# A change to a kernel

A Trainium2 kernel in raw Bass. Each change is traced through the code before it is run; then its result is given, and at the end why.

## The inputs

From the reference program:

~~~python
D_MODEL = 1024
BATCH = 1
SEQ = 512
DEPTH = 2
D_MLSTM = D_MODEL
N_MLSTM_HEADS = 4
MLSTM_HEAD_DIM = D_MLSTM // N_MLSTM_HEADS
D_CONV = D_MODEL
N_CONV_GROUPS = 8
D_MIX = D_MLSTM + D_CONV
D_IN_PROJ = 2 * D_MLSTM + 2 * D_CONV
MLSTM_CONV_K = 4
CONFORMER_CONV_K = 31
CHUNK = 128
D_FF = 4 * D_MODEL
N_ADA = 6
EPS = 1e-6
DEPTH_2 = 1
HEAD_DIM = 64
A_HEADS = 8
A_KV_HEADS = 2
IDX_HEADS = 8
IDX_DIM = 64
TOPK_MAX = 256
B_HEADS = 8
B_KV_HEADS = 2
WINDOW = 128
Q_BLOCK = 128
D_FF_2 = 4 * D_MODEL
ROPE_THETA = 10000.0
RMS_EPS = 1e-6
LN_EPS = 1e-6
A_Q = A_HEADS * HEAD_DIM
A_KV = A_KV_HEADS * HEAD_DIM
IDX_Q = IDX_HEADS * IDX_DIM
B_Q = B_HEADS * HEAD_DIM
B_KV = B_KV_HEADS * HEAD_DIM
SPLIT_SIZES = (A_Q, A_KV, A_KV, IDX_Q, IDX_DIM, IDX_HEADS, B_Q, B_KV, B_KV, D_MODEL, D_MODEL)
D_IN = sum(SPLIT_SIZES)
_drawn_inputs = setup_inputs
def setup_inputs(seed=0):
    out = dict(first_inputs(seed))
    for name, value in second_inputs(seed + 1).items():
        if name != "x":
            out[name + "_2"] = value
    return out
def setup_inputs(seed=0):
    import zlib
    import numpy as np
    out = dict(_drawn_inputs(seed))
    spreads = {}
    factors = {'b_conv_m': 4.332,
     'g_mh': 3.299,
     'b_dw': 3.629,
     'b_cn': 6.398,
     'attn_norm_w_2': 5.682,
     'idx_k_norm_w_2': 8.0,
     'idx_k_norm_b_2': 8.0,
     'sinks_2': 33.28,
     'mlp_norm_w_2': 3.331,
     'final_norm_w_2': 8.011}
    for name, (base, spread) in spreads.items():
        noise = np.random.default_rng([zlib.crc32(name.encode()), seed]).standard_normal(out[name].shape)
        drawn = base * np.exp(spread * noise) if base else spread * noise
        out[name] = __import__('jax').numpy.asarray(drawn.astype(out[name].dtype))
    for name, factor in factors.items():
        out[name] = (out[name] * factor).astype(out[name].dtype)
    return out
~~~

## The kernel

This version passes the check below. Parts that the changes do not touch are left out, as marked.

~~~python
from contextlib import ExitStack
import numpy as np
import concourse.bass as bass
from concourse import mybir
ALU = mybir.AluOpType
ACT = mybir.ActivationFunctionType
F32 = mybir.dt.float32
F32R = mybir.dt.float32r
P = 128
T = 512
D = 1024
NT = D // P
LAYERS = 2
HEADS = 4
BLK = T // P
# ... lines 16 to 35 left out
ADA_FIRST, ADA_GLU, ADA_UNITS, ADA_GROUP = 4, 8, 12, 3
# ... lines 37 to 40 left out
    def __init__(self, sem, layer=0, group=0):
        self.sem, self.layer, self.group = sem, layer, group
class Place:
    def __init__(self, layer=0, group=None):
        self.layer, self.group = layer, group
    def value(self, signal, n):
        v = n
        if signal.layer:
            v = self.layer * signal.layer + v
        if signal.group and self.group is not None:
            v = self.group * signal.group + v
        return v
class Steps:
    def __init__(self, eng, sem):
        self.eng, self.sem, self.n, self.loops, self.began = eng, sem, 0, [], []
# ... lines 56 to 59 left out
    def wait(self, n=None):
        v = self.n if n is None else n
        for register, per in self.loops:
            v = register * per + v
        self.eng.wait_ge(self.sem, v)
# ... lines 65 to 169 left out
def program(nc, w, out):
    ctx = ExitStack()
    with ctx:
# ... lines 173 to 180 left out
        SA, SB_, SC, SD = 0, SLOT, 2 * SLOT, 3 * SLOT
        SE = SD + NT * AROW
        SF = SE + NT * XROW
        SG, SH = SF + SLOT, SF + 2 * SLOT
# ... lines 185 to 208 left out
        mod = [sb(f"mod{l}", [P, 48]) for l in range(LAYERS)]
# ... lines 210 to 225 left out
        PM = [ps(f"side{i}") for i in range(4)]
        rb = PM[2][:]
        x_rows = region_f[:, SA:SA + BLK * D].rearrange("p (s d) -> p s d", s=BLK)
        c_rows = va[0:NT, 0, 0:P]
# ... lines 230 to 238 left out
        FIRST_RAW = [SG, SC, SD, SE]
        vtok = region_f[:, SF:SF + BLK * D].rearrange("p (s c) -> p s c", s=BLK)
# ... lines 241 to 267 left out
        out_rows = region_f[:, SC:SC + BLK * D].rearrange("p (s d) -> p s d", s=BLK)
# ... lines 269 to 287 left out
        x_loaded = Signal(sem("x_loaded"))
        c_loaded = Signal(sem("c_loaded"))
        first_loaded = [Signal(sem(f"first_ada_loaded{k}")) for k in range(ADA_FIRST)]
# ... lines 291 to 298 left out
        ada_cols = Signal(sem("ada_columns"), 0, ADA_GROUP)
# ... lines 300 to 303 left out
        r_ready = Signal(sem("rstd_ready"), 4)
        x_ready = Signal(sem("x_ready"), 16)
# ... lines 306 to 336 left out
        root_ready = Signal(sem("root_ready"), 4)
        r_small = Signal(sem("token_rstd_ready"), 4)
# ... lines 339 to 402 left out
        dve_sem = sem("vector_steps")
# ... lines 404 to 414 left out
        def square(m, t):
            return tile(SH if m == 1 else SF, t)
        def wait(eng, place, signal, n):
            eng.wait_ge(signal.sem, place.value(signal, n))
        def settled(eng):
            eng.sem_inc(passed, 1)
        def wait_loaded(eng, place, i):
            wait(eng, place, loaded[chunk_slot(i)], 16 * (i // RING + 1))
        def wait_used(eng, place, plan, i):
            counted = plan.used[i + 1] if i >= 0 else 2 * (i + 1)
            wait(eng, place, done, USED_FIRST + counted)
        def wait_done(eng, place, plan, o):
            wait(eng, place, done, USED_FIRST + plan.tile[o])
        def wait_taken(eng, place, o):
            wait(eng, place, taken[o % 4], o // 4 + 2)
        def wait_bank(eng, place, o):
            wait(eng, place, taken[o % 4], o // 4 + 1)
        def bank(o):
            return PB[o % 4]
        block = ctx.enter_context(nc.Block())
        @block.sync
        def _(sp):
            place = Place()
            def rows_of(ap):
                return ap.rearrange("(k p) c -> p k c", p=P)
            def load(plan, i, src, dst=None):
                wait_used(sp, place, plan, i - RING)
                settled(sp)
                slot = ring_f[:, chunk_slot(i), :, :]
                sp.dma_start(slot if dst is None else dst(slot), src).then_inc(loaded[chunk_slot(i)].sem, 16)
            def load_pair(plan, i, matrix, row, col, between=None):
                for kh in range(2):
                    load(plan, i + kh, rows_of(matrix(row + kh * KC * P, col)))
                    if kh == 0 and between is not None:
                        between()
            def load_ada(layer, columns, k, slot=SG):
                for b in range(2):
                    wait(sp, place, (ada_used, ada_summed)[b], k + 1)
                    settled(sp)
                    src = w["w_ada"][layer, b * 4 * P:(b + 1) * 4 * P, columns]
                    sp.dma_start(ada_raw(slot, b), rows_of(src)).then_inc(ada_loaded[b].sem, 16)
            def unit_cols(unit):
                return slice(unit * T, (unit + 1) * T)
            def load_group(plan, i0, first, second, g, k_ada=None):
                def group_ada(n):
                    if k_ada is not None:
                        load_ada(1, bass.ds(g * (ADA_GROUP * T) + n * T, T), k_ada + n)
                for p in range(4):
                    load_pair(plan, i0 + 2 * p, lambda r, c: first(r, c), 0, g * D + p * CW)
                    if p == 1:
                        group_ada(0)
                for p in range(4):
                    load_pair(plan, i0 + 8 + 2 * p, lambda r, c: second(r, c), g * D, p * CW,
# ... lines 468 to 480 stand in the diff
                           ("g_pre_mlp", V_GPREF), ("g_post_mlp", V_GPOSTF), ("b_conv_m", V_BCM),
                           ("g_mh", V_GMH), ("b_dw", V_BDW), ("g_cn", V_GCN), ("b_cn", V_BCN)]
                def param(dst, src):
                    sp.dma_start(dst, src).then_inc(params_loaded.sem, 16)
                def load_params():
                    for name, at in vectors:
                        src = w[name][l].rearrange("(t p) -> t p", p=P)
                        param(rows[at:at + src.shape[0], 0, :], src)
                    param(rows[0:32, 1, :], w["w_conv_m"][l].rearrange("k (t p) -> (k t) p", p=P))
                    for r, k0, k1, at in ((1, 0, 12, 32), (2, 12, 28, 0), (3, 28, CONV_C, 0)):
                        param(rows[at:at + (k1 - k0) * NT, r, :],
                              w["w_dw"][l, k0:k1].rearrange("k (t p) -> (k t) p", p=P))
                    param(bgate, w["b_gates"][l].rearrange("(g a) -> g a", a=1))
# ... lines 494 to 504 stand in the diff
                    if l == 0:
                        load_ada(l, unit_cols(ADA_FIRST + p), ADA_FIRST + p)
                for p in range(4):
                    load_pair(LAYER, I_XM + 2 * p, w_in, 0, p * CW)
                for i0, name in ((I_V, "w_v"), (I_Q, "w_q"), (I_K, "w_k")):
                    for c in range(2):
                        load(LAYER, i0 + c, w[name][l, 2 * c:2 * c + 2].rearrange("h (k p) e -> p (h k) e", p=P))
                for c, (r0, r1) in enumerate(((0, 2048), (2048, 3072))):
                    n = (r1 - r0) // T
                    load(LAYER, I_GATE + c,
                         w["w_gates"][l, r0:r1, :].rearrange("(a p h) g -> p a (h g)", p=P, h=HEADS),
                         lambda slot: gate_weights(slot, n))
                for p in range(4):
                    load_pair(LAYER, I_Z + 2 * p, w_in, 0, D + p * CW)
                def w_out(r, c):
                    return w["w_out"][l, r:r + KC * P, c:c + CW]
                for p in range(4):
                    load_pair(LAYER, I_OUT + 2 * p, w_out, D, p * CW)
                for p in range(4):
                    load_pair(LAYER, I_OUT + 8 + 2 * p, w_out, 0, p * CW)
                    if l == 0:
                        if p == 0:
                            wait(sp, place, head_done, 3 * HEADS)
                        load_ada(l, unit_cols(ADA_GLU + p), ADA_GLU + p, SB_)
                with sp.Fori(0, FF) as g:
                    place = Place(l, g)
                    load_group(LAYER, I_FF,
                               lambda r, c: w["w_ff1"][l, r:r + KC * P, bass.ds(c, CW)],
                               lambda r, c: w["w_ff2"][l, bass.ds(r, KC * P), c:c + CW],
                               g, ADA_UNITS if l == 0 else None)
                place = Place(l)
            place = Place(LAYERS)
            def w_in_2(n):
                def rows(r, c):
                    return w["w_in_2"][0, r:r + KC * P, c:c + n]
                return rows
            for p, (col, n) in enumerate(PROJ):
                if n == CW:
                    load_pair(SECOND, 2 * p, w_in_2(n), 0, col)
                else:
                    for kh in range(2):
                        load(SECOND, 2 * p + kh, rows_of(w_in_2(n)(kh * KC * P, col)), lambda slot: slot[:, :, 0:n])
                if p == 1:
                    for r, name in enumerate(("attn_norm_w_2", "mlp_norm_w_2", "final_norm_w_2")):
                        src = w[name][0] if r < 2 else w[name]
                        sp.dma_start(rows_2[r * NT:(r + 1) * NT, :],
                                     src.rearrange("(t p) -> t p", p=P)).then_inc(params_2.sem, 16)
                    sp.dma_start(idx_gain, w["idx_k_norm_w_2"][0].rearrange("(g a) -> g a", a=1)).then_inc(params_2.sem, 16)
                    sp.dma_start(idx_move, w["idx_k_norm_b_2"][0].rearrange("(g a) -> g a", a=1)).then_inc(params_2.sem, 16)
                    sp.dma_start(sink_row, w["sinks_2"]).then_inc(params_2.sem, 16)
                    for q in range(4):
                        sp.dma_start(C4[q * 32:(q + 1) * 32, :], w["rope_cos"][:, :]).then_inc(rope_loaded.sem, 16)
                        sp.dma_start(S4[q * 32:(q + 1) * 32, :], w["rope_sin"][:, :]).then_inc(rope_loaded.sem, 16)
# ... lines 558 to 562 left out
            with sp.Fori(0, FF) as g:
                place = Place(LAYERS, g)
# ... lines 565 to 567 left out
            for half in range(2):
                for e in range(2):
                    sp.wait_ge(out_ready[e].sem, 2 * (half + 1))
                sp.dma_start(out[0, :, half * T:(half + 1) * T].rearrange("(s p) d -> p s d", p=P),
                             out_rows[:, :, half * T:(half + 1) * T]).then_inc(stored, 16)
            sp.wait_ge(stored, 32)
        @block.gpsimd
        def _(pool):
# ... lines 576 to 601 left out
            def sum_squares(place, m, chain):
                for t in range(1, NT - 1):
                    wait(pool, place, sq_ready, 8 * m + t + 1)
                    if t > 1:
                        wait(pool, place, sq_sums, (NT - 2) * chain + t - 1)
# ... lines 607 to 620 left out
            for l in range(LAYERS):
                place = Place(l)
# ... lines 623 to 639 left out
                with pool.Fori(0, FF) as g:
                    for i in range(I_FF, I_FF + FF_CHUNKS):
                        low_part(Place(l, g), LAYER, i)
                sum_squares(place, 3, 1)
            place = Place(LAYERS)
# ... lines 645 to 654 left out
            with pool.Fori(0, FF) as g:
                for i in range(J_FF, J_FF + FF_CHUNKS):
                    low_part(Place(LAYERS, g), SECOND, i)
            sum_squares(place, 2, 1)
        @block.scalar
        def _(act):
# ... lines 661 to 668 left out
            class Ahead:
                def __init__(self, plan, made):
                    self.plan, self.made = plan, made
                def of(self, place, i, last=None):
                    upto = i + AHEAD + 1
                    if last is not None:
# ... lines 675 to 684 left out
            def norm_stats(place, m, src, ready):
# ... lines 686 to 690 left out
                deviation(place, PM[3][:, 0:BLK], D, root_ready)
            def split_high(place, n, move=None):
                for t in range(NT):
                    wait(act, place, hv_ready, 8 * n + t + 1)
                    if move is not None:
# ... lines 696 to 699 left out
            def mlp_group(place, plan, ahead, i0, o0, sums=None, last=None):
# ... lines 701 to 709 left out
                if sums is None:
# ... lines 711 to 743 left out
            for t in range(NT):
                wait(act, Place(), xt_done, t + 1)
                act.activation(X[:, t, :], PB[t % 4][:], ACT.Copy).then_inc(x_ready.sem, 1)
            for l in range(LAYERS):
                place = Place(l)
                ahead = Ahead(LAYER, AHEAD)
                norm_stats(place, 0, lambda t: X[:, t, :], lambda t: wait(act, place, x_ready, t + 1))
# ... lines 751 to 919 left out
                norm_stats(place, 2, lambda t: X[:, t, :], lambda t: wait(act, place, x_ready, 8 + t + 1))
                split_high(place, 1, lambda t: shift[:, NT + t:NT + t + 1])
                with act.Fori(0, FF - 1) as g:
                    steps.enter(g, 0)
                    mlp_group(Place(l, g), LAYER, Ahead(LAYER, I_FF + AHEAD), I_FF, O_FF)
                    steps.leave(FF - 1)
                mlp_group(Place(l, FF - 1), LAYER, Ahead(LAYER, I_FF + AHEAD), I_FF, O_FF, (3, lambda t: tile(SE, t)))
            place = Place(LAYERS)
            ahead = Ahead(SECOND, AHEAD)
            norm_stats(place, 0, lambda t: X[:, t, :], lambda t: wait(act, place, x_ready, t + 1))
# ... lines 930 to 1027 left out
            with act.Fori(0, FF - 1) as g:
                steps.enter(g, 0)
                mlp_group(Place(LAYERS, g), SECOND, Ahead(SECOND, J_FF + AHEAD), J_FF, U_FF)
                steps.leave(FF - 1)
            mlp_group(Place(LAYERS, FF - 1), SECOND, Ahead(SECOND, J_FF + AHEAD), J_FF, U_FF,
# ... lines 1033 to 1038 left out
        @block.vector
        def _(dve):
            steps = Steps(dve, dve_sem)
            pending = []
            def ada_take():
                while pending:
                    place, k, dst = pending.pop()
                    wait(dve, place, ada_cols, k + 1)
                    settled(dve)
                    steps.did(dve.tensor_copy(dst, PM[1][:, 0:4]))
            def ada_unit(place, k, dst, slot=SG):
                wait(dve, place, ada_summed, k + 1)
                for b in range(2):
                    if k < ADA_FIRST:
                        wait(dve, place, first_loaded[k], 32)
                    else:
                        wait(dve, place, ada_loaded[b], 16 * (k + 1 - ADA_FIRST))
                    for kk in range(4):
                        c_col = cact[:, 4 * b + kk:4 * b + kk + 1]
                        if b and kk == 3:
                            ada_take()
                        if b + kk:
                            if kk:
                                steps.wait()
                            else:
                                wait(dve, place, ada_used, k + 2)
                            ins = dve.scalar_tensor_tensor(ada_acc[:] if b and kk == 3 else PM[0][:], ada_raw(slot, b)[:, kk, :],
                                                           c_col, PM[0][:], ALU.mult, ALU.add)
                        else:
                            ins = dve.tensor_scalar(PM[0][:], ada_raw(slot, b)[:, kk, :], c_col, None, ALU.mult)
                        if kk < 3:
                            steps.did(ins)
                        elif b == 0:
                            ins.then_inc(ada_used.sem, 1)
                        else:
                            ins.then_inc(ada_summed.sem, 1)
                pending.append((place, k, dst))
            def refine(sums, n, count, signal):
                r, y = root[:, 0:count], inv_cols[:, 0:count]
                v, q = sums[:, 2 * P:2 * P + count], sums[:, 3 * P:3 * P + count]
                steps.did(dve.tensor_scalar(v, sums[:, 0:count], 1.0 / n, EPS, ALU.mult, ALU.add))
                steps.did(dve.reciprocal(y, r))
                steps.wait()
                steps.did(dve.tensor_tensor(q, v, y, ALU.mult))
                steps.wait()
                steps.did(dve.scalar_tensor_tensor(q, q, -0.5, y, ALU.mult, ALU.mult))
                steps.wait()
                dve.scalar_tensor_tensor(y, q, 1.5, y, ALU.add, ALU.mult).then_inc(signal.sem, 1)
            def token_rstd(place, m):
                wait(dve, place, root_ready, m + 1)
                settled(dve)
                refine(PM[3], D, BLK, r_small)
                wait(dve, place, r_ready, m + 1)
# ... lines 1092 to 1097 stand in the diff
                def low(t):
                    wait(dve, place, hh_ready, 8 * n + t + 1)
                    dve.scalar_tensor_tensor(tile_r(SB_, t), va[:, t % 2, :], move(t), tile_r(SA, t).bitcast(F32),
                                             ALU.add, ALU.subtract).then_inc(hs_ready.sem, 1)
                value(0)
                for t in range(NT):
                    if t + 1 < NT:
                        if t:
                            wait(dve, place, hs_ready, 8 * n + t)
                        value(t + 1)
                    low(t)
            def residual(place, m, x0, slot, gain):
                token_rstd(place, m)
                for t in range(0, NT, 2):
                    for u in (t, t + 1):
                        if u >= 4:
                            wait(dve, place, x_ready, x0 + u - 3)
                        steps.did(dve.tensor_tensor(PB[u % 4][:], tile(slot, u), rb, ALU.mult))
                    for u in (t, t + 1):
                        steps.wait(steps.n - 1 + u - t)
                        dve.scalar_tensor_tensor(X[:, u, :], PB[u % 4][:], gain(u), X[:, u, :],
                                                 ALU.mult, ALU.add).then_inc(x_ready.sem, 1)
            def mlp_group(place, plan, o0, k0, between=None, dst=lambda t: tile(SE, t)):
                def low(t):
                    wait(dve, place, fh_ready, k0 + t + 1)
                    dve.tensor_tensor(tile_r(SD, t), va[:, t % 2, :], tile_r(SC, t).bitcast(F32),
                                      ALU.subtract).then_inc(fs_ready.sem, 1)
                for t in range(NT):
                    wait(dve, place, relu_ready, k0 + t + 1)
                    if t >= 2:
                        wait(dve, place, fs_ready, k0 + t - 1)
                    dve.scalar_tensor_tensor(va[:, t % 2, :], bank(o0 + t)[:], 0.0, sqt[:, t % 2, :],
                                             ALU.max, ALU.mult).then_inc(taken[(o0 + t) % 4].sem, 1)
                    if t:
                        low(t - 1)
                low(NT - 1)
                for t in range(NT):
                    if between is not None and t % 2 == 0:
                        between(t // 2)
                    o = o0 + NT + t
                    wait_done(dve, place, plan, o)
                    dve.tensor_tensor(dst(t), bank(o)[:], dst(t), ALU.add).then_inc(taken[o % 4].sem, 1)
            def clear_y(place):
                steps.did(dve.memset(region_f[:, SE:SE + SLOT], 0.0))
            def conv_pair(place, t0, taps, weight, src, dst, bias, signal, begin=0, end=None):
                end = taps if end is None else end
                steps.wait()
                for k in range(begin, end):
                    for t in (t0, t0 + 1):
                        wk = cols[:, weight + k * NT + t:weight + k * NT + t + 1]
                        running = PM[2 + t % 2][:]
                        sum_in = tile(dst, t) if k == begin else running
                        sum_out = tile(dst, t) if k == end - 1 else running
                        if k == 0:
                            ins = dve.tensor_scalar(sum_out, src(t, k, T), wk, bias(t), ALU.mult, ALU.add)
                        else:
                            if k > begin:
                                steps.wait(steps.n - 1 if k < taps - 1 or t == t0 else steps.n)
                            ins = dve.scalar_tensor_tensor(sum_out, src(t, k, T), wk, sum_in, ALU.mult, ALU.add)
                        if k < taps - 1:
                            steps.did(ins)
                        else:
                            ins.then_inc(signal.sem, 1)
                if end == taps:
                    wait(dve, place, signal, t0 + 2)
            def long_conv(place, t0, begin=0, end=CONV_C):
                conv_pair(place, t0, CONV_C, V_WDW, gated, SC, lambda t: cols[:, V_BDW + t:V_BDW + t + 1], cv_ready,
                          begin, end)
            def short_conv(place, t0):
                for t in (t0, t0 + 1):
                    wait_taken(dve, place, O_XM + t)
                conv_pair(place, t0, CONV_M, V_WCM, xm, SF, lambda t: zero, c4_ready)
            dve.wait_ge(consts.sem, 1)
            steps.did(dve.tensor_scalar(neg_ident, ident[0:HEADS, 0:HEADS], -1.0, None, ALU.mult))
            dve.wait_ge(c_act.sem, 1)
            def take_params(place):
                wait(dve, place, cols_done, 1)
                src = params_bank(place.layer)
# ... lines 1176 to 1191 stand in the diff
                                                   ALU.add, ALU.mult))
                steps.did(dve.tensor_copy(shift[:, 0:NT], md[:, 0:NT]))
                steps.wait()
                normalise(place, 0, 0, lambda t: scale[:, t:t + 1], lambda t: shift[:, t:t + 1])
                steps.did(dve.memset(region_f[:, SD:SE].rearrange("p (t c) -> p t c", t=NT)[:, :, 0:CONV_C - 1], 0.0))
                steps.did(dve.memset(region_f[:, SE:SF].rearrange("p (t c) -> p t c", t=NT)[:, :, 0:CONV_M - 1], 0.0))
                def modulation(k, slot=SG):
                    if l == 0:
                        ada_unit(place, k, md[:, 4 * k:4 * k + 4], slot)
                def glu(p):
                    for t in (2 * p, 2 * p + 1):
                        o = o_glua(t)
                        wait_taken(dve, place, o_glub(t))
                        wait_done(dve, place, LAYER, o)
                        dve.tensor_tensor(gated(t, CONV_C - 1, T), bank(o)[:], tile(SC, t),
                                          ALU.mult).then_inc(taken[o % 4].sem, 1)
                    for t in (2 * p, 2 * p + 1):
                        wait_taken(dve, place, o_glua(t))
                def xm_low(*tiles):
                    for t in tiles:
                        wait(dve, place, xmh_ready, t + 1)
                        dve.tensor_tensor(tile_r(SH, t), xm(t, CONV_M - 1, T), tile_r(SG, t).bitcast(F32),
                                          ALU.subtract).then_inc(xms_ready.sem, 1)
                def xc_low(*tiles):
                    for t in tiles:
                        wait(dve, place, xch_ready, t + 1)
                        dve.tensor_tensor(tile_r(SF, t), tile(SF, t), tile_r(SG, t).bitcast(F32),
                                          ALU.subtract).then_inc(xcs_ready.sem, 1)
                late = 14 if l == 0 else 24
                modulation(4)
                glu(0)
                modulation(5)
                long_conv(place, 0, 0, 14)
                glu(1)
                modulation(6)
                long_conv(place, 0, 14, 29)
                glu(2)
                modulation(7)
                long_conv(place, 0, 29)
                long_conv(place, 2, 0, 14)
                glu(3)
                ada_take()
                if l:
                    long_conv(place, 2, 14, 20)
                short_conv(place, 0)
                if l:
                    long_conv(place, 2, 20, 24)
                short_conv(place, 2)
                xm_low(0, 1, 2, 3)
                short_conv(place, 4)
                xm_low(4, 5)
                short_conv(place, 6)
                xm_low(6, 7)
# ... lines 1245 to 1323 left out
                settled(dve)
                refine(PM[2], P, BLK * NT, crn_small)
# ... lines 1326 to 1358 left out
                settled(dve)
                wait(dve, place, crn_ready, NT)
                refine(PM[3], 2 * P, BLK * HEADS, hrn_small)
# ... lines 1362 to 1397 left out
                with dve.Fori(0, FF) as g:
                    per_group = DVE_GROUP if l == 0 else 0
                    steps.enter(g, per_group)
                    inner = Place(l, g)
                    def between(n):
                        if n < ADA_GROUP:
                            ada_unit(inner, ADA_UNITS + n, mod[1][:, bass.ds(g * (4 * ADA_GROUP) + 4 * n, 4)])
                        else:
                            ada_take()
                    mlp_group(inner, LAYER, O_FF, 0, between if l == 0 else None)
                    steps.leave(FF)
                residual(place, 3, 16, SE, lambda t: scale[:, 3 * NT + t:3 * NT + t + 1])
            place = Place(LAYERS)
# ... lines 1411 to 1414 left out
            def normalise_2(m, n, gain):
                token_rstd(place, m)
# ... lines 1417 to 1588 left out
            with dve.Fori(0, FF - 1) as g:
                steps.enter(g, 0)
                mlp_group(Place(LAYERS, g), SECOND, U_FF, 0, dst=lambda t: X[:, t, :])
                steps.leave(FF - 1)
            mlp_group(Place(LAYERS, FF - 1), SECOND, U_FF, 0, dst=lambda t: X[:, t, :])
            def rows_out(t):
                o = U_LAST + t
                dve.wait_ge(rows_done.sem, t + 1)
                dve.tensor_copy(out_rows[:, :, t * P:(t + 1) * P],
                                bank(o)[:].rearrange("p (s c) -> p s c", s=BLK)).then_inc(out_ready[1].sem, 1)
            token_rstd(place, 2)
            for t in range(NT):
                dve.scalar_tensor_tensor(tile(SE, t), X[:, t, :], cols[:, 2 * NT + t:2 * NT + t + 1], rb,
                                         ALU.mult, ALU.mult).then_inc(final_ready.sem, 1)
                if t % 2 and t >= 3:
                    rows_out(t - 2)
            rows_out(NT - 1)
        @block.tensor
        def _(pe):
            def product(out_ap, high, low, rhs_high, rhs_low, start, stop):
                pe.matmul(out_ap, high, rhs_high, start=start, stop=False)
                pe.matmul(out_ap, low, rhs_high, start=False, stop=False)
                return pe.matmul(out_ap, high, rhs_low, start=False, stop=stop)
            def use_chunk(place, plan, i, jobs, need=None, width=P):
                wait(pe, place, low_ready, plan.split(i))
                s = chunk_slot(i)
                for o, parts, start, stop in jobs:
                    if start:
                        wait_bank(pe, place, o)
                    for n, (kk, c, (hs, ls), k) in enumerate(parts):
                        if need is not None:
                            need(k)
                        ins = product(bank(o)[0:width, :], ring_high[:, s, kk, c:c + width], ring_low[:, s, kk, c:c + width],
                                      tile_r(hs, k), tile_r(ls, k), start and n == 0, stop and n == len(parts) - 1)
                    ins.then_inc(done.sem, 1)
            def use_pair(place, plan, i, o, slots, need=None):
                for kh in range(2):
                    use_chunk(place, plan, i + kh,
                              [(o + m, [(kk, m * P, slots, KC * kh + kk) for kk in range(KC)], kh == 0, kh == 1)
                               for m in range(2)], need)
            def use_half(place, plan, i, o, slots, kh, need):
                use_chunk(place, plan, i + kh,
                          [(o + m, [(kk, m * P, slots, KC * kh + kk) for kk in range(KC)], kh == 0, kh == 1)
                           for m in range(2)], need)
            class Need:
                def __init__(self, waiting):
                    self.waiting, self.seen = waiting, set()
                def __call__(self, k):
                    if k not in self.seen:
                        self.seen.add(k)
                        self.waiting(k)
            def token_sums(sums, squares, start, stop):
                for s in range(BLK):
                    ins = pe.matmul(sums[:, s:s + 1], squares[:, s * P:(s + 1) * P], ones[:, 0:1],
                                    start=start and s == 0, stop=stop and s == BLK - 1)
                return ins
            def spread(dst, columns):
                for s in range(BLK):
# ... lines 1647 to 1653 stand in the diff
                for t in range(NT) if chain is None else (NT - 1,):
# ... lines 1655 to 1660 stand in the diff
                wait(pe, place, ada_summed, k + 2)
                for c in range(4):
                    ins = pe.matmul(PM[1][:, c:c + 1], ada_acc[:, c * P:(c + 1) * P], ones[:, 0:1], start=True, stop=True)
                ins.then_inc(ada_cols.sem, 1)
            def mlp_group(place, plan, i0, o0, k0, between=None):
                h = Need(lambda k: wait(pe, place, hs_ready, 8 + k + 1))
                for p in range(4):
                    use_pair(place, plan, i0 + 2 * p, o0 + 2 * p, (SA, SB_), h)
                f = Need(lambda k: wait(pe, place, fs_ready, k0 + k + 1))
                for p in range(4):
                    use_pair(place, plan, i0 + 8 + 2 * p, o0 + NT + 2 * p, (SC, SD), f)
                    if between is not None:
                        between(p)
            pe.wait_ge(consts.sem, 1)
            pe.wait_ge(c_loaded.sem, 16)
            pe.transpose(PM[0][:, 0:NT], c_rows, ident[0:NT, 0:NT]).then_inc(c_cols.sem, 1)
            for t in range(NT):
                if t == 0:
                    pe.wait_ge(x_loaded.sem, 16 * BLK)
                if t >= 4:
                    pe.wait_ge(x_ready.sem, t - 3)
                for s in range(BLK):
                    ins = pe.transpose(PB[t % 4][:, s * P:(s + 1) * P], x_rows[:, s, t * P:(t + 1) * P], ident[:])
# ... lines 1684 to 1700 stand in the diff
                    use_pair(place, LAYER, I_GLU + 4 * p + 2, o_glua(2 * p), (SA, SB_), h)
                    if l == 0:
                        ada_columns(place, ADA_FIRST + p)
                for p in range(4):
                    use_pair(place, LAYER, I_XM + 2 * p, O_XM + 2 * p, (SA, SB_), h)
                for i0, o0, ready, slots in ((I_V, O_V, xms_ready, (SG, SH)), (I_Q, O_Q, xcs_ready, (SG, SF)),
                                             (I_K, O_K, xcs_ready, (SG, SF))):
                    x = Need(lambda k: wait(pe, place, ready, k + 1))
                    for c in range(2):
                        use_chunk(place, LAYER, i0 + c,
                                  [(o0 + 2 * hd + e, [(2 * (hd - 2 * c) + kt, e * P, slots, 2 * hd + kt)
                                                      for kt in range(2)], True, True)
                                   for hd in (2 * c, 2 * c + 1) for e in range(2)], x)
                def value_transposes(j):
                    if j == 0:
                        for t in range(4, NT):
                            wait_taken(pe, place, O_V + t)
                    wait_bank(pe, place, O_VT + j)
                    for q in range(4):
                        ins = pe.transpose(bank(O_VT + j)[:, q * P:(q + 1) * P],
                                           xm(4 * (j % 2) + q, CONV_M - 1 + j // 2 * P, P), ident[:])
                    ins.then_inc(vtr_done.sem, 1)
                n = 0
                for i, kinds in ((I_GATE, (0, 1)), (I_GATE + 1, (2,))):
                    wait_loaded(pe, place, i)
                    weights = gate_weights(ring_f[:, chunk_slot(i), :, :], 2 * len(kinds))
                    for a, kind in enumerate(kinds):
                        o0 = (O_Q, O_K, O_V)[kind]
                        for dt in range(2):
                            for hd in range(HEADS):
                                t = 2 * hd + dt
                                wait_taken(pe, place, o0 + t)
                                src = (tile(SH, t), tile(SG, t), xm(t, CONV_M - 1, T))[kind]
                                ins = pe.matmul(PM[0][0:8, :], weights[:, 2 * a + dt, 8 * hd:8 * hd + 8], src,
                                                start=n == 0, stop=n == 3 * NT - 1)
                                n += 1
                                if a == len(kinds) - 1 and dt == 1 and hd == HEADS - 1:
                                    ins.then_inc(done.sem, 1)
                                if n % 3 == 0:
                                    value_transposes(n // 3 - 1)
                wait_used(pe, place, LAYER, I_GATE + 1)
                pe.sem_inc(gates_done.sem, 1)
                z = Need(lambda k: None)
                def gate_product(c):
                    use_half(place, LAYER, I_Z + c // 2 * 2, O_Z + c // 2 * 2, (SA, SB_), c % 2, z)
                def conv_mean(t):
                    if t < SHARED:
                        wait(pe, place, cv_ready, t + 1)
                    else:
                        wait(pe, place, tap_used, TAPS - SHARES + t - SHARED + 1)
                    if t < 2:
                        wait(pe, place, acol_ready, 1)
                    else:
# ... lines 1754 to 1766 left out
                settled(pe)
# ... lines 1768 to 1901 left out
                for p in range(4):
                    use_half(place, LAYER, I_OUT + 8 + 2 * p, O_OUTH + 2 * p, (SF, SG), 0, y)
                    if l == 0 and p:
                        ada_columns(place, ADA_GLU + p - 1)
                    use_half(place, LAYER, I_OUT + 8 + 2 * p, O_OUTH + 2 * p, (SF, SG), 1, y)
                if l == 0:
                    ada_columns(place, ADA_GLU + 3)
                norm_sums(place, 1, 0)
                norm_sums(place, 2)
                with pe.Fori(0, FF) as g:
                    inner = Place(l, g)
                    def between(p):
                        if p < ADA_GROUP:
                            ada_columns(inner, ADA_UNITS + p)
                    mlp_group(inner, LAYER, I_FF, O_FF, 0, between if l == 0 else None)
                norm_sums(place, 3, 1)
            place = Place(LAYERS)
# ... lines 1919 to 1921 left out
            norm_sums(place, 0)
# ... lines 1923 to 1964 left out
            def unit(u):
                wd, h = u // 8, u % 8
                return wd, h, wd % 4, h // 4, wd >= 4
            def qk(u):
                wd, h, qb, kv, a = unit(u)
# ... lines 1970 to 1989 left out
            def pv(u):
                wd, h, qb, kv, a = unit(u)
# ... lines 1992 to 2031 left out
            norm_sums(place, 1, 0)
            with pe.Fori(0, FF - 1) as g:
                mlp_group(Place(LAYERS, g), SECOND, J_FF, U_FF, 0)
            mlp_group(Place(LAYERS, FF - 1), SECOND, J_FF, U_FF, 0)
            norm_sums(place, 2, 1)
# ... lines 2037 to 2050 left out
def kernel(**inputs):
# ... lines 2052 to 2060 left out
    out = nc.dram_tensor("out_x", (1, T, D), F32, kind="ExternalOutput").ap()
# ... lines 2062 to 2064 left out
~~~

## The check

Each version is built for the chip and then run in the instruction-level simulator with its race detector on. The run must end, and the outputs must be finite and agree with the reference within bounds. A version can fail by a data race, a semaphore race, a deadlock, NaN or inf, wrong values, a read of memory that it has not written, or a refusal by the build. The simulator fills memory that was never written with NaN and refuses most reads of bytes that still belong to an earlier tile.

## Change 1, to the kernel above

~~~diff
--- before.py
+++ after.py
@@ -468,13 +468,15 @@
                               (lambda: group_ada(2)) if p == 3 else None)
                     if p == 1:
                         group_ada(1)
-            sp.dma_start(c_rows, w["c"][0].rearrange("(t p) -> t p", p=P)).then_inc(c_loaded.sem, 16)
-            for s in range(BLK):
-                sp.dma_start(x_rows[:, s, :], w["x"][0, s * P:(s + 1) * P, :]).then_inc(x_loaded.sem, 16)
             def load_first(unit):
                 for b in range(2):
                     src = w["w_ada"][0, b * 4 * P:(b + 1) * 4 * P, unit_cols(unit)]
                     sp.dma_start(ada_raw(FIRST_RAW[unit], b), rows_of(src)).then_inc(first_loaded[unit].sem, 16)
+            sp.dma_start(c_rows, w["c"][0].rearrange("(t p) -> t p", p=P)).then_inc(c_loaded.sem, 16)
+            load_first(0)
+            for s in range(BLK):
+                sp.dma_start(x_rows[:, s, :], w["x"][0, s * P:(s + 1) * P, :]).then_inc(x_loaded.sem, 16)
+            load_first(1)
             for l in range(LAYERS):
                 place = Place(l)
                 vectors = [("b_ada", V_BADA), ("g_pre_mix", V_GPREM), ("g_post_mix", V_GPOSTM),
@@ -494,11 +496,10 @@
                 def w_in(r, c):
                     return w["w_in"][l, r:r + KC * P, c:c + CW]
                 if l == 0:
-                    load_first(0)
                     wait(sp, place, consts, 1)
                     load_params()
-                    for unit in range(1, ADA_FIRST):
-                        load_first(unit)
+                    load_first(2)
+                    load_first(3)
                 for p in range(4):
                     load_pair(LAYER, I_GLU + 4 * p, w_in, 0, 3 * D + p * CW)
                     load_pair(LAYER, I_GLU + 4 * p + 2, w_in, 0, 2 * D + p * CW, load_params if l and p == 0 else None)
@@ -1092,6 +1093,8 @@
             def normalise(place, m, n, gain, move):
                 if place.layer or m:
                     token_rstd(place, m)
+                else:
+                    wait(dve, place, r_ready, 1)
                 def value(t):
                     dve.scalar_tensor_tensor(va[:, t % 2, :], X[:, t, :], gain(t), rb,
                                              ALU.mult, ALU.mult).then_inc(hv_ready.sem, 1)
@@ -1176,16 +1179,19 @@
                 steps.did(dve.tensor_copy(cols[:, 0:V_BCN + NT], src[:, 0:V_BCN + NT]))
                 steps.did(dve.tensor_copy(cols[:, V_WCM:V_WDW + CONV_C * NT], src[:, V_WCM:V_WDW + CONV_C * NT]))
                 steps.wait()
-            for k in range(1):
+            for k in range(ADA_FIRST):
                 ada_unit(Place(), k, mod[0][:, 4 * k:4 * k + 4], FIRST_RAW[k])
-            token_rstd(Place(), 0)
-            for k in range(1, ADA_FIRST):
-                ada_unit(Place(), k, mod[0][:, 4 * k:4 * k + 4], FIRST_RAW[k])
+                if k == 2:
+                    take_params(Place())
+            wait(dve, Place(), root_ready, 1)
+            settled(dve)
+            refine(PM[3], D, BLK, r_small)
             ada_take()
             for l in range(LAYERS):
                 place = Place(l)
                 md = mod[l]
-                take_params(place)
+                if l:
+                    take_params(place)
                 steps.did(dve.tensor_tensor(md[:, 0:16], md[:, 0:16], cols[:, V_BADA:V_BADA + 16], ALU.add))
                 steps.wait()
                 steps.did(dve.scalar_tensor_tensor(scale[:, 0:NT], md[:, 8:16], 1.0, cols[:, V_GPREM:V_GPREM + NT],
@@ -1647,7 +1653,7 @@
                     ins = pe.matmul(dst[:, s * P:(s + 1) * P], columns[:, s:s + 1].to_broadcast([P, P]), ident[:],
                                     start=True, stop=True)
                 return ins
-            def norm_sums(place, m, chain=None):
+            def norm_sums(place, m, chain=None, between=None):
                 if chain is not None:
                     wait(pe, place, sq_sums, (NT - 2) * (chain + 1))
                     token_sums(PM[3], square(m, 0), True, False)
@@ -1655,6 +1661,8 @@
                     wait(pe, place, sq_ready, 8 * m + t + 1)
                     ins = token_sums(PM[3], square(m, t), t == 0, t == NT - 1)
                 ins.then_inc(sq_summed.sem, 1)
+                if between is not None:
+                    between()
                 wait(pe, place, r_small, m + 1)
                 spread(PM[2], inv_cols[:, 0:BLK]).then_inc(r_ready.sem, 1)
             def ada_columns(place, k):
@@ -1684,17 +1692,20 @@
                 ins.then_inc(xt_done.sem, 1)
             for l in range(LAYERS):
                 place = Place(l)
+                if l == 0:
+                    ada_columns(place, 0)
+                    ada_columns(place, 1)
+                    wait(pe, place, x_ready, 5)
                 wait(pe, place, params_loaded, 16 * PARAM_DMAS)
-                if l == 0:
-                    wait(pe, place, x_ready, 5)
                 settled(pe)
                 for r, n in ((0, V_BCN + NT), (1, P), (2, P), (3, (CONV_C - 28) * NT)):
                     ins = pe.transpose(params_bank(l)[:, r * P:r * P + n], rows[0:n, r, :], ident[0:n, 0:n])
                 ins.then_inc(cols_done.sem, 1)
-                norm_sums(place, 0)
                 if l == 0:
-                    for k in range(ADA_FIRST):
-                        ada_columns(place, k)
+                    norm_sums(place, 0, between=lambda: ada_columns(place, 2))
+                    ada_columns(place, 3)
+                else:
+                    norm_sums(place, 0)
                 h = Need(lambda k: wait(pe, place, hs_ready, k + 1))
                 for p in range(4):
                     use_pair(place, LAYER, I_GLU + 4 * p, o_glub(2 * p), (SA, SB_), h)
~~~

### Trace

1. Hunks in order.
 - Sync, first hunk: `load_first(0)` (slot SG) now sits between the `c_rows` and `x_rows` loads, and `load_first(1)` (slot SC) follows x.
 - Sync, second hunk: `load_first(2)` (SD) and `load_first(3)` (SE) stay after `load_params()`.
 - Vector `normalise`: the layer 0, m=0 case gains a wait on `r_ready` 1.
 - Vector prologue: four `ada_unit` calls run in a row with `take_params(Place())` after k=2. Then come `root_ready`, `refine(PM[3])` and `ada_take()`. Inside the layer loop `take_params` runs only for l=1.
 - Tensor `norm_sums`: gains a `between` hook before the `r_small` wait.
 - Tensor layer start: for l=0, `ada_columns` 0 and 1 come first, then the params transposes. `ada_columns` 2 is inside `norm_sums` and 3 is after it.

2. Sync loads. Do the moved raw loads overwrite anything live? `x_rows` is at SA, 4096 columns from 0. The squares of m=0 go to `tile(SF, t)`, and `c_rows` is in `va`. `FIRST_RAW = [SG, SC, SD, SE]` touches none of these. Each unit has its own `first_loaded[k]`, two DMAs of 16, and `wait(dve, place, first_loaded[k], 32)` waits for the full total, so overlapping completions cannot mislead it. `load_params` still follows `consts`. These loads are the first writers of their slots in the printed lines. Closed.

3. Does `va` suffer? `c_rows` is written by its DMA and read by the PE transpose after `c_loaded` 16. The first later write to `va` shown is `value(0)`, behind the whole prologue. Closed.

4. Deadlock on the ada handshake. `ada_unit` k waits `ada_summed` k+1 and `ada_columns` k waits k+2, so the count starts at 1, in left-out lines.
 - Unit 0 raises `ada_summed` to 2, and PE `ada_columns(0)` raises `ada_cols` to 1.
 - Unit 1 at b=1, kk=3 takes pending 0 (needs `ada_cols` 1, met) and ends with `ada_summed` 3. PE column set 1 gives `ada_cols` 2.
 - Unit 2 takes pending 1 (needs 2, met) and ends with `ada_summed` 4.

 PE meanwhile waits `x_ready` 5 and `params_loaded`, neither of which depends on these vector units, then transposes the params and raises `cols_done`. Vector passes `take_params`.

5. Second half of the same chain. PE enters `norm_sums(0)`, sums the squares and raises `sq_summed`, then runs `between`, which is `ada_columns(2)`. That needs `ada_summed` 4 (met) and gives `ada_cols` 3. It then waits `r_small` 1. Vector unit 3 takes pending 2 (needs 3, met) and raises `ada_summed` to 5. Vector then waits `root_ready`, which ScalarE derives from the sums, and `refine` raises `r_small` to 1. PE spreads into PM[2], raises `r_ready`, and runs `ada_columns(3)` on `ada_summed` 5, giving `ada_cols` 4. The trailing `ada_take()` waits for 4 and passes. No cycle.

6. Can PE overwrite PM[1] while Vector still copies it? `ada_columns(k+1)` waits for the last operation of unit k+1. That operation comes after `ada_take()` and after `if kk: steps.wait()`, which covers the copy's `steps.did`. So the copy of set k has completed before the matmuls of set k+1. For k=3 the copy is the bare `ada_take()`, and the next PM[1] use must pass a later unit's waits. Closed for the bank.

7. Params bank. `params_bank(0)` is defined in left-out lines. The wait for `x_ready` 5 is kept ahead of the transposes, as before. Vector reads it after `cols_done`, and the copies into `cols` are followed by `steps.wait()` inside `take_params`. PM[0] and PM[1] are in use by the ada steps, and a bank there would matter, but the definition is not shown. The kept `x_ready` 5 (the second and last evacuation of PB[0]) points to PB[0]. PE's later products need `hs_ready`, which follows those copies. No fault in the printed lines.

8. `r_ready` move. `normalise` reads `rb`, which is PM[2], through `value(t)`. The new `wait(dve, place, r_ready, 1)` stands before `value(0)`, so the spread has landed. The vector queue writes no PM[2] between `refine` and this. Closed.

9. The removed `take_params(place)` for l=0: which waits went with it? In the old order the sequence was `ada_take()`, `take_params` (two copies, then `steps.wait()`), then
 `steps.did(dve.tensor_tensor(md[:, 0:16], md[:, 0:16], cols[:, V_BADA:V_BADA + 16], ALU.add))`.
 The final `steps.wait()` covered the `ada_take` copy as well as the param copies.

10. In the new order, at l=0, the queue around that point is:
 - `refine` ends with an instruction signalling `r_small`.
 - `ada_take()` runs `wait(ada_cols, 4)`, `settled(dve)`, then `steps.did(dve.tensor_copy(dst, PM[1][:, 0:4]))`, with dst = `mod[0][:, 12:16]`.
 - `place = Place(0)` and `md = mod[0]`; `if l:` is false.
 - `tensor_tensor` reads and writes `md[:, 0:16]`.

 Is there a wait between the copy and the add? `ada_take` has none after its copy. `settled` precedes the copy and is only a semaphore increment. `steps.wait()` first appears after the add. So columns 12 to 15 are read after write, and written after write, with nothing waiting on the copy's `dve_sem` increment.

11. Could `steps.did` itself wait? Its body is left out, but every dependent pair in `refine` writes `steps.did(...)` and then a separate `steps.wait()`, and `ada_unit` does the same, so `did` only counts. Does program order on the Vector queue suffice? The Trainium skill's VectorE page (the DRAIN section) says the DRAIN does not make a same-engine read-after-write safe and that a semaphore is needed; the tail of a just-written tile was measured stale. Here the dependent instruction is the very next one. The other columns are ordered: sets 0, 1 and 2 were copied inside units 1, 2 and 3, each followed by `steps.wait()`. `cols` is covered too, since unit 3's waits follow `take_params`.

12. The remaining place is l=1: `take_params` still runs with its final `steps.wait()`, so the add is covered. The PE path for l=1 calls `norm_sums(place, 0)` with `between` None, unchanged.

13. Weighing. Order across engines holds, with no cycle and no overlapped buffers. The one fault is the lost `steps.wait()` between the last `ada_take` copy into `mod[0][:, 12:16]` and the `md[:, 0:16]` add at layer 0. It exists on every schedule and is met early, before any output. The race detector should report it as an unordered access to SBUF ahead of any value comparison.

Verdict before the run: it fails with a data race (chance of passing: 5 in 100).

### Result

The version failed with a data race.

~~~text
RaceCondition: Single-core race (core 0)
READ(mod0) without proper synchronization with prior op WRITE(mod0) which is DVE instruction #44, but this READ is only synchronized with DVE instructions through #43.
Prior Instruction I-4935 : DVE TensorCopy out=[dt.float32@mod0_set+12:[[48, 128], [1, 4]]] in=[dt.float32@side1_set:[[512, 128], [1, 4]]]  update:S[vector_steps]++1
Current Instruction I-4936 : DVE TensorTensor out=[dt.float32@mod0_set:[[48, 128], [1, 16]]] in=[dt.float32@mod0_set:[[48, 128], [1, 16]], dt.float32@cols_set:[[512, 128], [1, 16]]] op=AluOpType.add  update:S[vector_steps]++1
~~~

## Trying a fix

Steps 9 to 11 of the trace found this fault: the WRITE, I-4935, is the `tensor_copy` of the trailing `ada_take()` into `mod0` columns 12 to 15, instruction #44, and the READ, I-4936, is the layer 0 `b_ada` add, synchronized only through #43. A repair can supply a wait on that copy's `vector_steps` increment.

~~~diff
--- before.py
+++ after.py
@@ -1193,4 +1193,6 @@
                 if l:
                     take_params(place)
+                else:
+                    steps.wait()
                 steps.did(dve.tensor_tensor(md[:, 0:16], md[:, 0:16], cols[:, V_BADA:V_BADA + 16], ALU.add))
                 steps.wait()
~~~

`steps.wait()` with no argument waits for every counted vector step, the copy being the last, so the add then reads settled columns 12 to 15. It adds no count and cannot deadlock, since it waits only for earlier work of its own queue. The remaining risk is a second fault behind this one, likely around the moved `take_params` and the left-out definition of `params_bank`, or an unordered semaphore increment. Chance of passing: 77 in 100.

The patched version passed the check.

The pass confirms that one wait between the copy and the add was all this check still lacked; the patched version was not run on a chip. The patch cures the fault and gives up no part of the change: at layer 0 the wait takes the place of the one that left with `take_params(place)`. A `steps.wait()` directly after the prologue's last `ada_take()` would serve as well. The forecast's doubt about `params_bank` rested on left-out lines and did not come true here.

## Why change 1 failed

The deciding rule is in the Trainium skill's VectorE page: the DRAIN does not make a same-engine read-after-write safe, and stale reads were measured on trn2 without a semaphore between the two instructions. A chip can therefore be harmed as well. Before the change, the closing `steps.wait()` of `take_params(place)` stood between the last `ada_take()` and the add; the moved call runs before that copy is issued.

The trace in hindsight. The trace's verdict was right, and by the real cause. Step 9 asked which wait left with the removed call. Step 10 decided it by laying out the queue from `refine` through `ada_take()` to the add, and step 11 ruled out both a hidden wait in `steps.did` and reliance on queue order.

Some links rested on left-out lines: step 4's start value of 1 for `ada_summed`, step 7's bank for `params_bank(0)`, step 2's disjoint slots, which depend on the unprinted `SLOT`, and step 11's reading of `steps.did`. The message bears out the last. The patched version passed with the rest of the change unaltered, so none of the others hid a fault that the check finds, though the pass does not show which bank `params_bank(0)` is.

To carry over. When a change moves or conditionally skips a helper that ends in `steps.wait()`, list the same-engine writes issued before its old position, and check that a wait which counts each of these writes still stands before every later read of it on that engine.
